# A change to a kernel

A Trainium2 kernel in Tile. Each change is traced through the code before it is run; then its result is given, and at the end why.

## The inputs

From the reference program:

~~~python
D_MODEL = 1024
BATCH = 1
SEQ = 512
DEPTH = 1
EPS = 1e-6
A_HEAD_DIM = 64
A_HEADS_PER_GROUP = 4
A_GROUPS = ((128, 1), (512, 4), (2048, 16))
A_HEADS = A_HEADS_PER_GROUP * len(A_GROUPS)
A_WIDTH = A_HEADS * A_HEAD_DIM
A_OUT = A_HEADS_PER_GROUP * A_HEAD_DIM
A_ROT_DIM = A_HEAD_DIM // 4
A_ROPE_THETA = 500000.0
B_HEADS = 8
B_NOPE = 64
B_ROPE = 32
B_QK = B_NOPE + B_ROPE
B_V = 64
B_Q_RANK = 512
B_KV_RANK = 256
B_ROPE_THETA = 10000.0
B_BLOCK = 128
B_OUT = B_HEADS * B_V
D_FF = 4 * D_MODEL
IN_A = 3 * A_WIDTH
IN_B = B_Q_RANK + B_KV_RANK + B_ROPE
IN_G = 2 * D_MODEL
IN_TOTAL = IN_A + IN_B + IN_G
CHUNK = 64
Q_BLOCK = 128
NEG_BIG = -1e30
EXP_CLIP = 60.0
D_MIX = D_MODEL
N_MIXERS = 4
GROUP_W = D_MIX // N_MIXERS
S5_CH = 16
S5_GROUPS = GROUP_W // S5_CH
S5_STATE = 64
S5_DT_MIN = 1e-3
S5_DT_MAX = 1e-1
HG_HEADS = 4
HG_DH = GROUP_W // HG_HEADS
FOX_HEADS = 4
FOX_DH = GROUP_W // FOX_HEADS
ML_HEADS = 4
ML_DH = GROUP_W // ML_HEADS
ML_CONV = 4
F32 = jnp.float32
def setup_inputs(seed=0):
    out = dict(first_inputs(seed))
    for name, value in second_inputs(seed + 1).items():
        if name != "x":
            out[name + "_2"] = value
    return out
def setup_inputs(seed=0):
    import zlib
    import numpy as np
    out = dict(_drawn_inputs(seed))
    spreads = {}
    factors = {'b_gate': 7.981,
     's5_lambda_re_2': 64.0,
     's5_c_re_2': 2.726,
     'mix_gain_2': 5.301,
     'ln_mix_pre_2': 3.481,
     'ln_mix_post_2': 4.694,
     'ln_ffn_pre_2': 4.369,
     'ln_ffn_post_2': 22.994,
     's5_b_re_2': 2.791,
     's5_b_im_2': 2.947,
     's5_c_im_2': 5.696}
    for name, (base, spread) in spreads.items():
        noise = np.random.default_rng([zlib.crc32(name.encode()), seed]).standard_normal(out[name].shape)
        drawn = base * np.exp(spread * noise) if base else spread * noise
        out[name] = jnp.asarray(drawn.astype(out[name].dtype))
    for name, factor in factors.items():
        out[name] = (out[name] * factor).astype(out[name].dtype)
    return out
~~~

## The kernel

This version passes the check below. Parts that the changes do not touch are left out, as marked.

~~~python
import math
from contextlib import ExitStack, contextmanager
import numpy as np
import concourse.bass as bass
import concourse.tile as tile
from concourse import mybir
from concourse._compat import with_exitstack
F32 = mybir.dt.float32
F32R = mybir.dt.float32r
BF16 = mybir.dt.bfloat16
U32 = mybir.dt.uint32
I32 = mybir.dt.int32
AF = mybir.ActivationFunctionType
OP = mybir.AluOpType
AX = mybir.AxisListType
D = 1024
T = 512
# ... lines 18 to 24 left out
def _units():
    u = {}
    qkv = {"q": 0, "k": 768, "v": 1536}
    def rows(k0, n):
        return [128 * (k0 + i) for i in range(n)]
    for g in range(3):
        for nm in ("q", "k", "v"):
            c = list(range(qkv[nm] + 256 * g, qkv[nm] + 256 * g + 256))
            if nm == "v" and g == 0:
                c += list(range(3072, 3104))
            for h, (k0, n) in enumerate(TMK[len(c)]):
# ... lines 36 to 46 stand in the diff
        u["oa", q] = ("w_o_a", rows(0, 2), list(range(512 * q, 512 * q + 512)))
    for q in range(4):
        u["ob", q] = ("w_o_b", rows(0, 4), list(range(256 * q, 256 * q + 256)))
    for m in range(8):
        u["out", m] = ("w_out", rows(0, 8), list(range(128 * m, 128 * m + 128)))
    for m in range(32):
        u["ff1", m] = ("w_ff1", rows(0, 8), list(range(128 * m, 128 * m + 128)))
    for m in range(8):
        for g, n in enumerate(FF1):
            u["ff2", m, g] = ("w_ff2", rows(sum(FF1[:g]), n), list(range(128 * m, 128 * m + 128)))
    for nm, c0 in (("s5u", 0), ("hq", 256), ("hf", 512), ("fq", 1280), ("fk", 1536), ("mq", 2052), ("mk", 2308)):
        for m in range(2):
            u[nm, m] = ("w_in_2", rows(0, 8), list(range(c0 + 128 * m, c0 + 128 * m + 128)))
    for nm, c0 in (("hi", 768), ("hg", 1024), ("fv", 1792), ("mv", 2564), ("mo", 2820)):
# ... lines 61 to 63 left out
        for h, (k0, n) in enumerate(TMK[len(c)]):
# ... lines 65 to 74 left out
UNITS = _units()
# ... lines 76 to 81 left out
PV = {}
# ... lines 83 to 149 left out
        c0 = c[0]
# ... lines 151 to 178 left out
def program(ctx: ExitStack, tc: tile.TileContext, A, out):
    nc = tc.nc
    PE, ACT, DVE, POOL = nc.tensor, nc.scalar, nc.vector, nc.gpsimd
    GLOBAL = {"xs": 16, "h": 8, "g": 18}
    WB = (3, 5)
    HEAD, TAIL = 3, 3
    cp = ctx.enter_context(tc.tile_pool(name="cst", bufs=1))
    wpool = ctx.enter_context(tc.tile_pool(name="w", bufs=1))
    gpool = ctx.enter_context(tc.tile_pool(name="glob", bufs=1))
    psum = ctx.enter_context(tc.tile_pool(name="ps", bufs=1, space=bass.MemoryType.PSUM))
    dram = ctx.enter_context(tc.tile_pool(name="scr", bufs=1, space=bass.MemoryType.DRAM))
# ... lines 190 to 192 left out
    def phase(name, **bufs):
        with ExitStack() as st:
            CTX.bufs = bufs
            for a, n in (("cp", "c"), ("sp", "s"), ("up", "u")):
                setattr(CTX, a, st.enter_context(tc.tile_pool(name=f"{n}_{name}", bufs=1, reuse_waits="tile")))
            yield
    def u(nm="u", dt=F32, tag="u"):
        if tag in GLOBAL:
            return gpool.tile([128, 512], dt, name=nm, tag=tag, bufs=GLOBAL[tag])
        return CTX.up.tile([128, 512], dt, name=nm, tag=tag, bufs=CTX.bufs[tag])
    def acc():
        return psum.tile([128, 512], F32, name="acc", tag="acc", bufs=4)
    def mps():
        return psum.tile([128, 512], F32, name="mps", tag="mps", bufs=2)
    def ops():
        return psum.tile([128, 512], F32, name="ops", tag="ops", bufs=2)
    def small(n, nm="s", bufs=8, p=128):
        return CTX.sp.tile([p, n], F32, name=nm, tag=f"s{nm}", bufs=bufs)
# ... lines 211 to 217 left out
    ident, ones, tri = (cv(n) for n in ("ident", "ones", "tri"))
    identb = cp.tile([128, 128], BF16, name="identb")
    def pvc(k, i=0, n=1):
        o, _ = PV[k]
        return pv[:, o + i:o + i + n]
# ... lines 223 to 243 left out
    def wunit(*key):
        return wload([key[0] if len(key) == 1 else key])[0]
    def ktiles(units, col=0, n=128):
        return [(hi[:, k, col:col + n], lo[:, k, col:col + n]) for hi, lo in units for k in range(hi.shape[1])]
    def wtile(keys, eng=DVE):
        return ktiles([wload([key], eng=eng)[0] for key in keys])
    def wrows(nm, n, eng=DVE):
        return ktiles([wload([(nm, h)], eng=eng)[0] for h in range(len(TMK[n]))], 0, n)
    def mm3(ps, w, x, first, last):
        PE.matmul(ps, lhsT=w[0], rhs=x[0], start=first, stop=False)
        PE.matmul(ps, lhsT=w[0], rhs=x[1], start=False, stop=False)
        PE.matmul(ps, lhsT=w[1], rhs=x[0], start=False, stop=last)
    def split(src, scale=None, tag="u", nm="sp"):
        hi, lo = u(nm + "h", F32R, tag=tag), u(nm + "l", F32R, tag=tag)
        if scale is None:
            ACT.copy(hi, src)
            DVE.tensor_tensor(lo, src, hi.bitcast(F32), op=OP.subtract)
        else:
            ACT.activation(hi, src, AF.Copy, scale=scale)
            DVE.scalar_tensor_tensor(lo, src, scale, hi.bitcast(F32), op0=OP.mult, op1=OP.subtract)
        return hi, lo
    def last_pe():
        return next(i for i in reversed(nc.cur_bb.bb.instructions) if i.engine == mybir.EngineType.PE)
    ALL = slice(0, T)
    HALF = (slice(0, 256), slice(256, 512))
    def lin(ps, w, xs, ts=ALL, ks=None):
        n = len(xs)
        for k in ks or range(n):
            mm3(ps, w[k], (xs[k][0][:, ts], xs[k][1][:, ts]), k == 0, k == n - 1)
    def lin_fm(xs, keys, eng=DVE):
        ps = acc()
        lin(ps, wtile(keys, eng), xs)
        return ps
    @contextmanager
    def in_order(engine):
        ins = nc.cur_bb.bb.instructions
        mark = ins[-1]
        yield
        start = next(k for k in reversed(range(len(ins))) if ins[k] is mark) + 1
        prev = None
        for i in [i for i in ins[start:] if i.engine == engine]:
            if prev is not None:
                tc.add_manual_dep(i, prev.name, mybir.DependencyInfo(
                    mybir.DependencyClass.NoSync, mybir.DependencyReason.DATA), reason="in order")
            prev = i
# ... lines 289 to 297 left out
    def layer(ms, keys, xs, sink, first=0, carry=None, last=0, post=None, nxt=None, early=0, late=None):
# ... lines 299 to 330 left out
        for i, m in enumerate(body):
# ... lines 332 to 334 left out
            else:
                ps = lin_fm(xs, keys(m), POOL if head and i < 2 else DVE)
            sink(m, ps, ALL)
        if tail:
            ws = {m: wtile(keys(m)) for m in tail}
            for m in tail:
                ps = acc()[:, 0:256]
                lin(ps, ws[m], xs, HALF[0])
                sink(m, ps, HALF[0])
            pss = {m: acc()[:, 0:256] for m in tail}
            woven([mm(pss[m], ws[m], k, HALF[1]) for m in tail for k in range(n)],
                  {3: lambda: post.sums(HALF[0]), 13: lambda: post.spread(HALF[0])})
# ... lines 347 to 352 stand in the diff
            wh, wl = w[k]
            xh, xl = pick(xs[k][0]), pick(xs[k][1])
            mm3(ps, (xh, xl), (wh[:, c0:c0 + n], wl[:, c0:c0 + n]), k == 0, k == K - 1)
    class SumSq:
        def __init__(self):
            self.t, self.seen, self.extra = None, set(), {}
        def add(self, src, ts=ALL, eng=None, keep=False):
            if self.t is None:
                self.t = gpool.tile([128, 512], F32, name="ss", tag="ss", bufs=3)
            n = (ts.start, ts.stop)
            if n == (0, T):
# ... lines 364 to 373 left out
                s = gpool.tile([128, 256], F32, name="sq", tag="sq", bufs=4)
# ... lines 375 to 400 left out
        DVE.tensor_scalar(t.bitcast(I32), xh.bitcast(I32), 1, None, op0=OP.logical_shift_right)
        DVE.tensor_scalar(dst.bitcast(I32), t.bitcast(I32), -1.0, 1597463007.0, op0=OP.mult, op1=OP.add)
        DVE.tensor_scalar(xh, xh, -0.5, None, op0=OP.mult)
        for _ in range(3):
# ... lines 405 to 407 left out
    def spread(r, n=4):
        ps = mps()
        for i in range(n):
            PE.matmul(ps[:, 128 * i:128 * i + 128], lhsT=r[:, i:i + 1].to_broadcast([128, 128]), rhs=ident,
                      start=True, stop=True)
        return ps
    class Post:
        def __init__(self, gk, old, new, pre=None):
            self.gk, self.old, self.new, self.pre, self.ss = gk, old, new, pre, SumSq()
            self.ys = [u("y", tag="h") for _ in range(8)]
        def sink(self, m, ps, ts, part=None):
# ... lines 419 to 424 left out
        def sums(self, ts):
            j0, n = ts.start // 128, (ts.stop - ts.start) // 128
# ... lines 427 to 437 left out
        def spread(self, ts):
            self.R = spread(self.r, 2)[:, 0:256]
# ... lines 440 to 462 left out
    class Pre:
        def __init__(self, gk):
            self.gk, self.ss = gk, SumSq()
            self.xs = [(u("xh", F32R, tag="xs"), u("xl", F32R, tag="xs")) for _ in range(KD)]
            self.r = cp.tile([128, 4], F32, name=f"r_{gk}")
            self.R = None
# ... lines 469 to 471 left out
        def low(self, h, k, ts):
            hi, lo = self.xs[k]
            DVE.scalar_tensor_tensor(lo[:, ts], h[:, ts], pvc(self.gk, k), hi.bitcast(F32)[:, ts],
                                     op0=OP.mult, op1=OP.subtract)
        def rows(self):
            self.R = u("R")
        def sums(self, ts):
            rsq(self.r[:, ts.start // 128:ts.stop // 128], self.ss.sums(ts=ts), D)
        def spread(self, ts):
            ACT.copy(self.R[:, ts], spread(self.r[:, ts.start // 128:ts.stop // 128], 2)[:, 0:256])
    def rope(X, tab, rot, eng):
        m, h = X.shape[0:2]
        half = rot // 2
        t = small(256, "rope", 2)[0:m]
        t1 = t[:, 0:h * rot].rearrange("p (h r) -> p h r", h=h)
        t2 = t[:, h * rot:2 * h * rot].rearrange("p (h r) -> p h r", h=h)
        b = lambda a: a[:, None, :].to_broadcast([m, h, a.shape[1]])
        eng.tensor_tensor(t1, X, b(tab[:, 0:rot]), op=OP.mult)
        eng.tensor_tensor(t2[:, :, 0:half], X[:, :, half:rot], b(tab[:, rot:rot + half]), op=OP.mult)
        eng.tensor_tensor(t2[:, :, half:rot], X[:, :, 0:half], b(tab[:, rot + half:2 * rot]), op=OP.mult)
        eng.tensor_tensor(X, t1, t2, op=OP.add)
    def tokpick(g, j):
        if g == 0:
            return lambda a: a[:, 128 * j:128 * j + 128]
        return lambda a: a[:, j:T:4]
    def mix1(new):
        H = [u("H", tag="h") for _ in range(KD)]
        ropes = CTX.cp.tile([128, nm_ - nr], F32, name="ropes")
        maskb = CTX.cp.tile([128, 768], BF16, name="maskb")
        def rp(k, i, n):
            o = COFF[k][0] - nr + i * n
            return ropes[:, o:o + n]
        xs = []
# ... lines 505 to 519 left out
        zs, ssz = [], [SumSq(), SumSq()]
# ... lines 521 to 530 left out
        def shpick(b):
            lo, hi = max(128 * b - 64, 0), min(128 * b + 64, T)
            return lambda a: a[:, lo:hi]
        picks = [tokpick(g, j) for g in range(2) for j in range(4)] + [shpick(b) for b in range(5)]
        rps = ssx.sums(picks)
        r_tm = CTX.cp.tile([128, 13], F32, name="r_tm")
# ... lines 537 to 539 left out
        RX = u("RX")
        ACT.copy(RX, spread(r_tm))
        zps = mps()
        for c in range(2):
            for j in range(4):
                PE.matmul(zps[:, 4 * c + j:4 * c + j + 1], lhsT=ssz[c].t[:, 128 * j:128 * j + 128],
                          rhs=ones[:, 0:1], start=True, stop=True)
        rho = CTX.cp.tile([128, 8], F32, name="rho")
        r2 = small(4, "r2", 1)
        DVE.tensor_tensor(r2, r_tm[:, 0:4], r_tm[:, 0:4], op=OP.mult)
        for c in range(2):
            q = rho[:, 4 * c:4 * c + 4]
# ... lines 552 to 803 stand in the diff
                ua = wunit("oa", m // 4)
            if m % 2 == 0:
                ub = wunit("ob", m // 2)
            pa, pb = acc(), acc()
            lin(pa, ktiles([ua], 128 * (m % 4)), OA)
            lin(pb, ktiles([ub], 128 * (m % 2)), OB)
            ta, tb = gates[m], gates[8 + m]
            DVE.scalar_tensor_tensor(ta, ta, 1.0, pa, op0=OP.add, op1=OP.mult)
            DVE.scalar_tensor_tensor(tb, tb, 1.0, pb, op0=OP.add, op1=OP.mult)
            POOL.tensor_tensor(ta, ta, tb, op=OP.add)
            mix.append(split(ta, 0.5, tag="g", nm="mx"))
        po = Post("norm_mix_post", A["xT"], new)
# ... lines 816 to 821 stand in the diff
        part = add_part(post)
        for g, n in enumerate(sizes):
            ms = list(range(n0, n0 + n))
            todo = [x for m in ms[lead:] for x in tiles(m)]
            layer(todo, lambda key: [key], xs, sink, first=0 if g else HEAD, carry=carry)
            lead = 1 if g + 1 < len(sizes) else 0
            layer([x for m in range(n0 + n, n0 + n + lead) for x in tiles(m)], lambda key: [key], xs, sink)
# ... lines 829 to 831 left out
            layer(list(range(8)), lambda m: [down(m, g)], [hid[m] for m in ms],
# ... lines 833 to 844 left out
    def ffn1(carry, old, new, between):
# ... lines 846 to 848 left out
        def sink(key, ps, ts):
# ... lines 850 to 852 left out
            hi, lo = (t[:, ts] for t in hid[m])
# ... lines 854 to 862 left out
        po = Post("norm_mlp_post", old, new, r2)
# ... lines 864 to 874 left out
    class S5:
# ... lines 876 to 944 left out
        def maps(self, hb):
# ... lines 946 to 991 left out
            ks = u("ks", tag="s5")
# ... lines 993 to 995 left out
            od, _ = P2OFF["d"]
# ... lines 997 to 1001 left out
            tv = self.TM[hb].rearrange("p (b x) -> p b x", b=4)
# ... lines 1003 to 1005 left out
        def tables(self):
# ... lines 1007 to 1017 left out
            for s_ in range(7):
                n = 1 << s_
                for hb in range(2):
                    src = [f(self.CT[c][hb])[:, :, 0:n] for c in range(2)]
                    dst = [f(self.CT[c][hb])[:, :, n:2 * n] for c in range(2)]
# ... lines 1023 to 1027 left out
    def mix2(carry, old, new, s5):
# ... lines 1029 to 1043 left out
        xs, rt, RX = pre.xs, pre.r, pre.R
# ... lines 1045 to 1051 left out
        DVE.tensor_scalar(rh, rt, 0.5, None, op0=OP.mult)
        with in_order(mybir.EngineType.PE):
            Y, NC = mixers2(xs, rt, rh, RX, first, s5, p2, pc, wglu, causal, hm, one256)
        po, nxt = Post("ln_mix_post_2", old, new), Pre("ln_ffn_pre_2")
# ... lines 1056 to 1058 left out
    def mixers2(xs, rt, rh, RX, first, s5, p2, pc, wglu, causal, hm, one256):
        def fm(nm, m, sink, eng=DVE):
            w, ps = wtile([(nm, m)], eng), acc()
            lin(ps, w, xs, ks=range(0, 4))
            yield
            lin(ps, w, xs, ks=range(4, 8))
            sink(m, ps)
            yield
        def tm(nm, sink, n=256, eng=DVE):
            us = wrows(nm, n, eng)
            for j in range(4):
                ps = acc()
# ... lines 1071 to 1083 stand in the diff
            return [i for i in ins[k + 1:] if i.engine == engine and i.opcode == "Activation"]
        def last(engine):
            return next(i for i in reversed(nc.cur_bb.bb.instructions) if i.engine == engine)
        def two(nm, tag="u"):
            ts = [u(nm, tag=tag), u(nm, tag=tag)]
            return ts, [ts[j // 2][:, 256 * (j % 2):256 * (j % 2) + 256] for j in range(4)]
        f4 = lambda a: a.rearrange("p (b c) -> p b c", b=4)
        hsl = lambda h: slice(64 * h, 64 * h + 64)
        ACTE = mybir.EngineType.Activation
        mark = last(ACTE)
# ... lines 1094 to 1100 left out
        def s5_in(hb):
# ... lines 1102 to 1108 left out
            C, S = s5.CT[0][hb], s5.CT[1][hb]
# ... lines 1110 to 1122 left out
            X = [u("s5x") for _ in range(2)]
# ... lines 1124 to 1208 left out
                end = CTX.sp.tile([128, 4], F32, name="end", tag="end", bufs=3)[:, 0:n]
# ... lines 1210 to 1215 left out
        G = CTX.cp.tile([128, 4, 12], F32, name="G")
        _, HV = two("hv", "g")
# ... lines 1218 to 1417 left out
        class Headnorm:
            def __init__(self, O, mul, extra, gi, nm):
                self.O, self.mul, self.extra, self.gi = O, mul, extra, gi
                self.res = [(u(nm + "h", F32R), u(nm + "l", F32R)) for _ in range(2)]
            def part(self, i):
                O = self.O[i]
# ... lines 1424 to 1548 left out
        cm = gates_2b()
# ... lines 1550 to 1552 left out
        po = [ops(), ops()]
# ... lines 1554 to 1576 left out
        HO, _ = two("ho", "h")
# ... lines 1578 to 1588 left out
        MO, _ = two("mo")
# ... lines 1590 to 1615 left out
        items = [(i, h) for i in range(4) for h in range(4)]
        P, PT, cpo, cfl = {}, {}, {}, {}
# ... lines 1618 to 1635 left out
    def ffn2(carry, old, new):
        pre = carry[1]
        pre.rows()
        R = pre.R
# ... lines 1640 to 1656 left out
        po = Post("ln_ffn_post_2", old, new, pre.r)
        groups(FF2, lambda m: [("gate", m), ("up", m)], pre.xs, sink, carry, lambda m, g: ("down", m, g), hid, po, None)
# ... lines 1659 to 1684 left out
~~~

## The check

Each version is built for the chip and then run in the instruction-level simulator with its race detector on. The run must end, and the outputs must be finite and agree with the reference within bounds. A version can fail by a data race, a semaphore race, a deadlock, NaN or inf, wrong values, a read of memory that it has not written, or a refusal by the build. The simulator fills memory that was never written with NaN and refuses most reads of bytes that still belong to an earlier tile. Tile gives a tile its slot at its first write; tiles of one tag take their slots in the order in which the code first writes them, while other ready work may be reordered; a deadlock over slots is found when the kernel is built.

## Change 1, to the kernel above

~~~diff
--- before.py
+++ after.py
@@ -36,11 +36,12 @@
                 u[f"A{nm}{g}", h] = ("w_in", rows(k0, n), c)
     for m in range(6):
         u["Bz", m] = ("w_in", rows(0, 8), list(range(2304 + 128 * m, 2432 + 128 * m)))
-    for hh in range(2):
-        for h in range(2):
-            u["uq", hh, h] = ("mla_w_uq", rows(2 * h, 2), list(range(384 * hh, 384 * hh + 384)))
-    for hh in range(2):
-        u["ukv", hh] = ("mla_w_ukv", rows(0, 2), list(range(512 * hh, 512 * hh + 512)))
+    heads = lambda hs, w, c0, n: [w * h + c0 + i for h in hs for i in range(n)]
+    u["uqr"] = ("mla_w_uq", rows(0, 4), heads(range(8), 96, 64, 32))
+    u["uv"] = ("mla_w_ukv", rows(0, 2), heads(range(8), 128, 64, 64))
+    for p in range(4):
+        u["uq", p] = ("mla_w_uq", rows(0, 4), heads((2 * p, 2 * p + 1), 96, 0, 64))
+        u["uk", p] = ("mla_w_ukv", rows(0, 2), heads((2 * p, 2 * p + 1), 128, 0, 64))
     for m in range(16):
         u["G", m] = ("w_in", rows(0, 8), list(range(3104 + 128 * m, 3232 + 128 * m)))
     for q in range(2):
@@ -347,6 +348,20 @@
             for m in tail:
                 sink(m, pss[m], HALF[1])
             post.apply(HALF[0], nxt)
+    class Fill:
+        def __init__(self):
+            self.plan, self.later = [], None
+        def __call__(self, n=1):
+            for _ in range(n):
+                f, self.later = self.later, None
+                while self.plan:
+                    self.later = next(self.plan[0], 0)
+                    if self.later != 0:
+                        break
+                    self.later = None
+                    self.plan.pop(0)
+                if f is not None:
+                    f()
     def lin_tm(ps, xs, pick, w, c0, n):
         K = len(xs)
         for k in range(K):
@@ -552,252 +567,8 @@
             DVE.tensor_tensor(q, zps[:, 4 * c:4 * c + 4], r2, op=OP.mult)
             rsq(q, q, (512, 256)[c])
             DVE.tensor_tensor(q, q, r_tm[:, 0:4], op=OP.mult)
-        OG = {}
-        scr = dram.tile([3, T, 8], F32, name="scr")
-        kpeT = u("kpeT")[0:32]
-        def proj_v(g):
-            us = wrows(f"Av{g}", 288 if g == 0 else 256)
-            nt = 5 if g == 0 else 4
-            n = 288 if g == 0 else 256
-            V = []
-            for j in range(nt):
-                ps = acc()
-                m = 64 if g == 0 and j in (0, 4) else 128
-                lin_tm(ps[0:m, 0:n], xs, shpick(j) if g == 0 else tokpick(g, j), us, 0, n)
-                if j % 2 == 0:
-                    vt = u("va", tag="g")
-                v = vt[:, 256 * (j % 2):256 * (j % 2) + 256]
-                rc = 8 + j if g == 0 else 4 + j
-                ACT.activation(v[0:m], ps[0:m, 0:256], AF.Copy, scale=r_tm[0:m, rc:rc + 1])
-                if g == 0:
-                    kp = small(32, "kp", 2)
-                    ACT.activation(kp[0:m], ps[0:m, 256:288], AF.Copy, scale=r_tm[0:m, rc:rc + 1])
-                    rope(kp[0:m, None, :], rp("ropeS", j, 64)[0:m], 32, POOL)
-                    tp = mps()
-                    PE.transpose(tp[0:32, 0:m], kp[0:m], ident[0:m, 0:m])
-                    t0 = max(128 * j - 64, 0)
-                    ACT.copy(kpeT[:, t0:t0 + m], tp[0:32, 0:m])
-                V.append(v)
-            return V
-        def proj_qk(g, nm):
-            us = wrows(f"A{nm}{g}", 256)
-            res = [u(f"{nm}T", tag="g"), u(f"{nm}T", tag="g")]
-            for jp in range(2):
-                tp = mps()
-                tpv = tp.rearrange("p (a j t) -> p a j t", a=2, j=2)
-                for jj in range(2):
-                    j = 2 * jp + jj
-                    ps = acc()
-                    lin_tm(ps[:, 0:256], xs, tokpick(g, j), us, 0, 256)
-                    if jj == 0:
-                        tt = u("tm")
-                    t = tt[:, 256 * jj:256 * jj + 256]
-                    ACT.activation(t, ps[:, 0:256], AF.Copy, scale=r_tm[:, 4 * (g > 0) + j:4 * (g > 0) + j + 1])
-                    rope(t.rearrange("p (h d) -> p h d", h=4)[:, :, 0:16], rp("ropeA", 4 * (g > 0) + j, 32), 16, POOL)
-                    for a in range(2):
-                        PE.transpose(tpv[:, a, jj, :], t[:, 128 * a:128 * a + 128], ident)
-                for a in range(2):
-                    dst = res[a][:, 256 * jp:256 * jp + 256]
-                    (ACT.copy if a == 0 else DVE.tensor_copy)(dst, tpv[:, a].rearrange("p j t -> p (j t)"))
-            return res
-        def attn_a(g, QT, KT, V):
-            st = small(32, "st", 3)
-            stv = st.rearrange("p (j e) -> p j e", j=4)
-            OG[g] = [u("og", tag="h"), u("og", tag="h")]
-            def blocks(j):
-                if g:
-                    return [(128 * j, 128, V[j])]
-                lo, hi = max(128 * j - 64, 0), min(128 * j + 192, T)
-                mid = 128 * j + 64
-                return [(lo, mid - lo, V[j]), (mid, hi - mid, V[j + 1])]
-            step = 1 if g == 0 else 2
-            for j0 in range(0, 4, step):
-                js = range(j0, j0 + step)
-                nb = len(blocks(j0))
-                W = sum(x[1] for x in blocks(j0))
-                mo = 256 * min(j0, 1) if g == 0 else 512 + 128 * (g - 1)
-                po = ops()
-                pov = po[:, 0:256 * step].rearrange("p (a j t) -> p a j t", a=2, j=step)
-                for e in range(2):
-                    rr = slice(64 * e, 64 * e + 64)
-                    S = acc()
-                    P = u("P")
-                    tp = mps()
-                    PT = u("PT")
-                    Sv, Pv = (x.rearrange("p (j a k) -> p j a k", j=step, a=2)[:, :, :, 0:W] for x in (S, P))
-                    tpv, PTv = (x.rearrange("p (j a b q) -> p j a b q", j=step, a=2, b=nb) for x in (tp, PT))
-                    for jj, j in enumerate(js):
-                        k0 = blocks(j)[0][0]
-                        for a in range(2):
-                            PE.matmul(Sv[:, jj, a], lhsT=QT[a][rr, 128 * j:128 * j + 128],
-                                      rhs=KT[a][rr, k0:k0 + W], start=True, stop=False)
-                            PE.matmul(Sv[:, jj, a], lhsT=identb, rhs=maskb[:, mo:mo + W], start=False, stop=True)
-                    nm = stv[:, j0:j0 + step, e:4:2]
-                    DVE.tensor_reduce(nm, Sv, axis=AX.X, op=OP.max)
-                    DVE.tensor_scalar(nm, nm, -0.125, None, op0=OP.mult)
-                    for jj, j in enumerate(js):
-                        for a in range(2):
-                            h = 2 * a + e
-                            ACT.activation(Pv[:, jj, a], Sv[:, jj, a], AF.Exp, scale=0.125,
-                                           bias=stv[:, j, h:h + 1], accum_out=stv[:, j, 4 + h:5 + h])
-                    for jj, j in enumerate(js):
-                        for a in range(2):
-                            for b, (c0, w, _) in enumerate(blocks(j)):
-                                o = c0 - blocks(j)[0][0]
-                                PE.transpose(tpv[0:w, jj, a, b], Pv[:, jj, a, o:o + w], ident)
-                    cpy = DVE.tensor_copy if e == 0 else ACT.copy
-                    if W == 128 * nb:
-                        cpy(PT, tp)
-                    else:
-                        for b, (c0, w, _) in enumerate(blocks(j0)):
-                            cpy(PTv[0:w, 0, :, b], tpv[0:w, 0, :, b])
-                    for jj, j in enumerate(js):
-                        for a in range(2):
-                            h = 2 * a + e
-                            for b, (c0, w, vt) in enumerate(blocks(j)):
-                                PE.matmul(pov[rr, a, jj], lhsT=vt[0:w, 64 * h:64 * h + 64],
-                                          rhs=PTv[0:w, jj, a, b], start=(b == 0), stop=(b == nb - 1))
-                for a in range(2):
-                    dst = OG[g][a]
-                    if g == 0:
-                        dst = dst[:, None, 128 * j0:128 * j0 + 128]
-                    else:
-                        dst = dst.rearrange("p (t j) -> p j t", j=4)[:, j0:j0 + step, :]
-                    (ACT.copy if a == 0 else DVE.tensor_copy)(dst, pov[:, a])
-            pat = "(j p) e -> p j e" if g == 0 else "(p j) e -> p j e"
-            nc.sync.dma_start(out=scr[g].rearrange(pat, j=4), in_=stv)
-        def combine_a():
-            sn = small(96, "sn", 1)
-            snv = sn.rearrange("p (g i e) -> p g i e", g=3, i=4)
-            for g in range(3):
-                nc.sync.dma_start(out=snv[:, g], in_=scr[g].rearrange("(i p) e -> p i e", p=128))
-            M = small(16, "cm", 1)
-            Mv = M.rearrange("p (i h) -> p i h", i=4)
-            w = small(48, "cw", 1)
-            wv = w.rearrange("p (g i h) -> p g i h", g=3, i=4)
-            w2 = small(48, "cw2", 1)
-            w2v = w2.rearrange("p (g i h) -> p g i h", g=3, i=4)
-            DVE.tensor_tensor(Mv, snv[:, 0, :, 0:4], snv[:, 1, :, 0:4], op=OP.min)
-            DVE.tensor_tensor(Mv, Mv, snv[:, 2, :, 0:4], op=OP.min)
-            for g in range(3):
-                DVE.tensor_tensor(wv[:, g], Mv, snv[:, g, :, 0:4], op=OP.subtract)
-            ACT.activation(w, w, AF.Exp)
-            for g in range(3):
-                DVE.tensor_tensor(w2v[:, g], wv[:, g], snv[:, g, :, 4:8], op=OP.mult)
-            DVE.tensor_tensor(Mv, w2v[:, 0], w2v[:, 1], op=OP.add)
-            DVE.tensor_tensor(Mv, Mv, w2v[:, 2], op=OP.add)
-            DVE.reciprocal(M, M)
-            for g in range(3):
-                DVE.tensor_tensor(wv[:, g], wv[:, g], Mv, op=OP.mult)
-            for a in range(2):
-                for g in range(3):
-                    ps = mps()
-                    for i in range(4):
-                        for e in range(2):
-                            h = 2 * a + e
-                            PE.matmul(ps[64 * e:64 * e + 64, 128 * i:128 * i + 128],
-                                      lhsT=wv[:, g, i, h:h + 1].to_broadcast([128, 64]),
-                                      rhs=ident, start=True, stop=True)
-                    DVE.tensor_tensor(OG[g][a], ps, OG[g][a], op=OP.mult)
-                    if g:
-                        POOL.tensor_tensor(OG[0][a], OG[0][a], OG[g][a], op=OP.add)
-        sB = 96 ** -0.5
-        def proj_b(hh):
-            uq = ktiles([wunit("uq", hh, h) for h in range(2)], 0, 384)
-            qT = [u("qT", tag="g") for _ in range(4)]
-            kT = [u("kT", tag="g") for _ in range(4)]
-            Vb = []
-            for j in range(4):
-                ps = acc()
-                lin_tm(ps[:, 0:384], zs[0:4], tokpick(0, j), uq, 0, 384)
-                t = u("tmb")[:, 0:384]
-                ACT.activation(t, ps[:, 0:384], AF.Copy, scale=rho[:, j:j + 1])
-                tv = t.rearrange("p (h d) -> p h d", h=4)
-                rope(tv[:, :, 64:96], rp("ropeB", j, 64), 32, DVE)
-                tp = mps()
-                for h in range(4):
-                    PE.transpose(tp[0:96, 128 * h:128 * h + 128], tv[:, h, :], ident)
-                for h in range(4):
-                    (ACT.copy if h % 2 else DVE.tensor_copy)(qT[h][0:96, 128 * j:128 * j + 128],
-                                                             tp[0:96, 128 * h:128 * h + 128])
-            ukv = ktiles([wunit("ukv", hh)], 0, 512)
-            for h in range(4):
-                POOL.tensor_copy(kT[h][64:96, :], kpeT)
-            for j in range(4):
-                ps = acc()
-                lin_tm(ps, zs[4:6], tokpick(0, j), ukv, 0, 512)
-                if j % 2 == 0:
-                    t2, v2 = u("tmk"), u("vb", tag="g")
-                t = t2[:, 256 * (j % 2):256 * (j % 2) + 256].rearrange("p (h d) -> p h d", h=4)
-                v = v2[:, 256 * (j % 2):256 * (j % 2) + 256].rearrange("p (h d) -> p h d", h=4)
-                pv_ = ps.rearrange("p (h d) -> p h d", h=4)
-                ACT.activation(t, pv_[:, :, 0:64], AF.Copy, scale=rho[:, 4 + j:5 + j])
-                DVE.tensor_scalar(v, pv_[:, :, 64:128], rho[:, 4 + j:5 + j], None, op0=OP.mult)
-                Vb.append(v)
-                tp = mps()
-                for h in range(4):
-                    PE.transpose(tp[0:64, 128 * h:128 * h + 128], t[:, h, :], ident)
-                for h in range(4):
-                    (ACT.copy if h % 2 else DVE.tensor_copy)(kT[h][0:64, 128 * j:128 * j + 128],
-                                                             tp[0:64, 128 * h:128 * h + 128])
-            return qT, kT, Vb
-        OB = []
-        def attn_b(qT, kT, Vb):
-            for a in range(2):
-                rl = small(8, "rl", 2)
-                po = ops()
-                for i in range(4):
-                    for e in range(2):
-                        h = 2 * a + e
-                        S = acc()
-                        PE.matmul(S, lhsT=qT[h][0:96, 128 * i:128 * i + 128], rhs=kT[h][0:96, :],
-                                  start=True, stop=True)
-                        mx = small(1, "mxb", 6)
-                        DVE.tensor_reduce(mx, S, axis=AX.X, op=OP.max)
-                        DVE.tensor_scalar(mx, mx, -sB, None, op0=OP.mult)
-                        P = u("P")
-                        ACT.activation(P, S, AF.Exp, scale=sB, bias=mx, accum_out=rl[:, 2 * i + e:2 * i + e + 1])
-                        tp = mps()
-                        for kt in range(4):
-                            PE.transpose(tp[:, 128 * kt:128 * kt + 128], P[:, 128 * kt:128 * kt + 128], ident)
-                        PT = u("PT")
-                        (ACT.copy if e else DVE.tensor_copy)(PT, tp)
-                        for kt in range(4):
-                            PE.matmul(po[64 * e:64 * e + 64, 128 * i:128 * i + 128], lhsT=Vb[kt][:, h, :],
-                                      rhs=PT[:, 128 * kt:128 * kt + 128], start=(kt == 0), stop=(kt == 3))
-                DVE.reciprocal(rl, rl)
-                lb = mps()
-                for i in range(4):
-                    for e in range(2):
-                        PE.matmul(lb[64 * e:64 * e + 64, 128 * i:128 * i + 128],
-                                  lhsT=rl[:, 2 * i + e:2 * i + e + 1].to_broadcast([128, 64]),
-                                  rhs=ident, start=True, stop=True)
-                ob = u("ob", tag="h")
-                ACT.copy(ob, lb)
-                DVE.tensor_tensor(ob, po, ob, op=OP.mult)
-                OB.append(ob)
-        for g in range(3):
-            V = proj_v(g)
-            Q = proj_qk(g, "q")
-            K = proj_qk(g, "k")
-            attn_a(g, Q, K, V)
-        mark = last_pe()
-        combine_a()
-        attn_b(*proj_b(0))
-        attn_b(*proj_b(1))
-        mark2 = last_pe()
-        hb = CTX.cp.tile([128, 16], F32, name="hb")
-        DVE.tensor_scalar(hb, pvc("b_gate", 0, 16), 0.5, None, op0=OP.mult)
-        gates = []
-        for m in range(16):
-            with tc.issue_after(mark if m < 8 else mark2):
-                ps = lin_fm(xs, [("G", m)])
-            gt = u("gt", tag="g")
-            DVE.tensor_tensor(gt, ps, RX, op=OP.mult)
-            ACT.activation(gt, gt, AF.Tanh, scale=0.5, bias=hb[:, m:m + 1])
-            gates.append(gt)
-        OA = [split(OG[0][a], nm="oa", tag="z") for a in range(2)]
-        OB = [split(o, nm="ob", tag="z") for o in OB]
+        with in_order(mybir.EngineType.PE):
+            gates, OA, OB = mixers1(xs, zs, r_tm, rho, RX, rp, maskb, shpick)
         mix = []
         for m in range(8):
             if m % 4 == 0:
@@ -816,6 +587,320 @@
         pre = Pre("norm_mlp_pre")
         layer(list(range(8)), lambda m: [("out", m)], mix, po.sink, last=TAIL, post=po, nxt=pre)
         return po, pre
+    def mixers1(xs, zs, r_tm, rho, RX, rp, maskb, shpick):
+        fill = Fill()
+        scr = dram.tile([3, T, 8], F32, name="scr")
+        kpeT = u("kpeT")[0:32]
+        QKV = {g: {} for g in range(3)}
+        def proj_v(g):
+            n = 288 if g == 0 else 256
+            us = wrows(f"Av{g}", n)
+            V = QKV[g]["v"] = []
+            for j in range(5 if g == 0 else 4):
+                ps = acc()
+                m = 64 if g == 0 and j in (0, 4) else 128
+                lin_tm(ps[0:m, 0:n], xs, shpick(j) if g == 0 else tokpick(g, j), us, 0, n)
+                if j % 2 == 0:
+                    vt = u("va", tag="g")
+                v = vt[:, 256 * (j % 2):256 * (j % 2) + 256]
+                rc = 8 + j if g == 0 else 4 + j
+                ACT.activation(v[0:m], ps[0:m, 0:256], AF.Copy, scale=r_tm[0:m, rc:rc + 1])
+                V.append(v)
+                turn = None
+                if g == 0:
+                    kp = small(32, "kp", 3)
+                    ACT.activation(kp[0:m], ps[0:m, 256:288], AF.Copy, scale=r_tm[0:m, rc:rc + 1])
+                    rope(kp[0:m, None, :], rp("ropeS", j, 64)[0:m], 32, POOL)
+                    def turn(kp=kp, m=m, t0=max(128 * j - 64, 0)):
+                        tp = mps()
+                        PE.transpose(tp[0:32, 0:m], kp[0:m], ident[0:m, 0:m])
+                        ACT.copy(kpeT[:, t0:t0 + m], tp[0:32, 0:m])
+                yield turn
+        def proj_qk(g, nm):
+            us = wrows(f"A{nm}{g}", 256)
+            res = QKV[g][nm] = [u(f"{nm}T", tag="g"), u(f"{nm}T", tag="g")]
+            tps = {}
+            for j in range(4):
+                ps = acc()
+                lin_tm(ps[:, 0:256], xs, tokpick(g, j), us, 0, 256)
+                if j % 2 == 0:
+                    tt = u("tm")
+                t = tt[:, 256 * (j % 2):256 * (j % 2) + 256]
+                ACT.activation(t, ps[:, 0:256], AF.Copy, scale=r_tm[:, 4 * (g > 0) + j:4 * (g > 0) + j + 1])
+                rope(t.rearrange("p (h d) -> p h d", h=4)[:, :, 0:16], rp("ropeA", 4 * (g > 0) + j, 32), 16, POOL)
+                def turn(j=j, t=t):
+                    if j % 2 == 0:
+                        tps[j] = mps().rearrange("p (a j t) -> p a j t", a=2, j=2)
+                    tpv = tps[j - j % 2]
+                    for a in range(2):
+                        PE.transpose(tpv[:, a, j % 2, :], t[:, 128 * a:128 * a + 128], ident)
+                    if j % 2:
+                        for a in range(2):
+                            dst = res[a][:, 128 * (j - 1):128 * (j + 1)]
+                            (ACT.copy if a == 0 else DVE.tensor_copy)(dst, tpv[:, a].rearrange("p j t -> p (j t)"))
+                yield turn
+        VB = [u("vb", tag="g") for _ in range(4)]
+        QR = [u("qr", tag="g") for _ in range(2)]
+        kT = [u("kT", tag="g") for _ in range(4)]
+        qT = {}
+        sB = 96 ** -0.5
+        rq = CTX.cp.tile([128, 4], F32, name="rq")
+        RK = u("RK")
+        def rows_b():
+            DVE.tensor_scalar(rq, rho[:, 0:4], sB, None, op0=OP.mult)
+            ACT.copy(RK, spread(rho[:, 4:8]))
+        def proj_qr():
+            us = ktiles([wunit("uqr")], 0, 256)
+            for j in range(4):
+                ps = acc()
+                lin_tm(ps[:, 0:256], zs[0:4], tokpick(0, j), us, 0, 256)
+                if j % 2 == 0:
+                    tt = u("tm")
+                t = tt[:, 256 * (j % 2):256 * (j % 2) + 256]
+                ACT.copy(t, ps[:, 0:256])
+                tv = t.rearrange("p (h d) -> p h d", h=8)
+                for hs in (slice(0, 4), slice(4, 8)):
+                    rope(tv[:, hs], rp("ropeB", j, 64), 32, POOL)
+                def turn(j=j, t=t):
+                    tp = mps()
+                    for a in range(2):
+                        PE.transpose(tp[:, 128 * a:128 * a + 128], t[:, 128 * a:128 * a + 128], ident)
+                    for a in range(2):
+                        (DVE.tensor_copy if a else ACT.copy)(QR[a][:, 128 * j:128 * j + 128],
+                                                             tp[:, 128 * a:128 * a + 128])
+                yield turn
+            for k in kT:
+                POOL.tensor_copy(k[64:96], kpeT)
+        def proj_vb():
+            us = ktiles([wunit("uv")], 0, 512)
+            for j in range(4):
+                ps = acc()
+                lin_tm(ps, zs[4:6], tokpick(0, j), us, 0, 512)
+                ACT.activation(VB[j], ps, AF.Copy, scale=rho[:, 4 + j:5 + j])
+                yield
+        def proj_pair(p):
+            w = wtile([("uq", p)])
+            ps = acc()
+            lin(ps, w, zs[0:4])
+            for e in range(2):
+                h = 2 * p + e
+                qT[h] = u("qT", tag="g")
+                ACT.copy(qT[h][0:64], ps[64 * e:64 * e + 64])
+                POOL.tensor_copy(qT[h][64:96], QR[h // 4][32 * (h % 4):32 * (h % 4) + 32])
+            yield
+            w = wtile([("uk", p)])
+            ps = acc()
+            lin(ps, w, zs[4:6])
+            for e in range(2):
+                rr = slice(64 * e, 64 * e + 64)
+                DVE.tensor_tensor(kT[2 * (p % 2) + e][0:64], ps[rr], RK[rr], op=OP.mult)
+            yield
+        OG = {(g, jp): u("og", tag="h") for g in range(3) for jp in range(2)}
+        st = [small(32, "st", 3) for _ in range(3)]
+        stv = [t.rearrange("p (j e) -> p j e", j=4) for t in st]
+        pos = {}
+        class ItemA:
+            def __init__(self, g, j0, e):
+                self.g, self.j0, self.e = g, j0, e
+                self.step = 2 if g else 1
+                self.js = range(j0, j0 + self.step)
+                self.nb = len(self.blocks(j0))
+                self.W = sum(x[1] for x in self.blocks(j0))
+            def blocks(self, j):
+                if self.g:
+                    return [(128 * j, 128, j)]
+                lo, hi = max(128 * j - 64, 0), min(128 * j + 192, T)
+                mid = 128 * j + 64
+                return [(lo, mid - lo, j), (mid, hi - mid, j + 1)]
+            def view(self, x, nb):
+                return x.rearrange("p (j a b q) -> p j a b q", j=self.step, a=2, b=nb)
+            def scores(self):
+                g, j0, e, W, step = self.g, self.j0, self.e, self.W, self.step
+                rr = slice(64 * e, 64 * e + 64)
+                mo = 256 * min(j0, 1) if g == 0 else 512 + 128 * (g - 1)
+                S, self.P = acc(), u("P")
+                Sv, Pv = (self.view(x, 1)[:, :, :, 0, 0:W] for x in (S, self.P))
+                for jj, j in enumerate(self.js):
+                    k0 = self.blocks(j)[0][0]
+                    for a in range(2):
+                        PE.matmul(Sv[:, jj, a], lhsT=QKV[g]["q"][a][rr, 128 * j:128 * j + 128],
+                                  rhs=QKV[g]["k"][a][rr, k0:k0 + W], start=True, stop=False)
+                        PE.matmul(Sv[:, jj, a], lhsT=identb, rhs=maskb[:, mo:mo + W], start=False, stop=True)
+                s = stv[g]
+                nm = s[:, j0:j0 + step, e:4:2]
+                DVE.tensor_reduce(nm, Sv, axis=AX.X, op=OP.max)
+                DVE.tensor_scalar(nm, nm, -0.125, None, op0=OP.mult)
+                for jj, j in enumerate(self.js):
+                    for a in range(2):
+                        h = 2 * a + e
+                        ACT.activation(Pv[:, jj, a], Sv[:, jj, a], AF.Exp, scale=0.125,
+                                       bias=s[:, j, h:h + 1], accum_out=s[:, j, 4 + h:5 + h])
+            def turn(self):
+                tp, self.PT = mps(), u("PT")
+                Pv = self.view(self.P, 1)
+                tpv, PTv = (self.view(x, self.nb) for x in (tp, self.PT))
+                for jj, j in enumerate(self.js):
+                    for a in range(2):
+                        for b, (c0, w, _) in enumerate(self.blocks(j)):
+                            o = c0 - self.blocks(j)[0][0]
+                            PE.transpose(tpv[0:w, jj, a, b], Pv[:, jj, a, 0, o:o + w], ident)
+                cpy = DVE.tensor_copy if self.e == 0 else ACT.copy
+                if self.W == 128 * self.nb:
+                    cpy(self.PT, tp)
+                else:
+                    for b, (c0, w, _) in enumerate(self.blocks(self.j0)):
+                        cpy(PTv[0:w, 0, :, b], tpv[0:w, 0, :, b])
+            def out(self):
+                g, jp, e = self.g, self.j0 // 2, self.e
+                if (g, jp) not in pos:
+                    pos[g, jp] = ops()
+                po = pos[g, jp].rearrange("p (j h d) -> p j h d", j=2, h=4)
+                PTv = self.view(self.PT, self.nb)
+                for jj, j in enumerate(self.js):
+                    for a in range(2):
+                        h = 2 * a + e
+                        for b, (c0, w, v) in enumerate(self.blocks(j)):
+                            PE.matmul(po[:, j % 2, h], lhsT=PTv[0:w, jj, a, b],
+                                      rhs=QKV[g]["v"][v][0:w, 64 * h:64 * h + 64], start=(b == 0),
+                                      stop=(b == self.nb - 1))
+                if e and self.js[-1] % 2:
+                    (ACT.copy if jp else DVE.tensor_copy)(OG[g, jp], pos[g, jp])
+                    if jp:
+                        pat = "(j p) e -> p j e" if g == 0 else "(p j) e -> p j e"
+                        nc.sync.dma_start(out=scr[g].rearrange(pat, j=4), in_=stv[g])
+        def weights_a():
+            half_unit = lambda nm: gpool.tile([128, 256], F32, name=nm, tag="sq", bufs=4)
+            sn, cw = half_unit("sn")[:, 0:192], half_unit("cw")
+            s5_ = sn.rearrange("p (o i g e) -> p o i g e", o=2, i=4, g=3)
+            for o, pat in enumerate(("(i p) e -> p i e", "(p i) e -> p i e")):
+                for g in range(3):
+                    nc.sync.dma_start(out=s5_[:, o, :, g], in_=scr[g].rearrange(pat, i=4))
+            sv = sn.rearrange("p (x g e) -> p x g e", x=8, g=3)
+            M = cw[:, 0:32].rearrange("p (x h) -> p x h", x=8)
+            w, w2 = (cw[:, c:c + 96].rearrange("p (x g h) -> p x g h", x=8, g=3) for c in (32, 128))
+            DVE.tensor_tensor(M, sv[:, :, 0, 0:4], sv[:, :, 1, 0:4], op=OP.min)
+            DVE.tensor_tensor(M, M, sv[:, :, 2, 0:4], op=OP.min)
+            for g in range(3):
+                DVE.tensor_tensor(w[:, :, g], M, sv[:, :, g, 0:4], op=OP.subtract)
+            ACT.activation(w, w, AF.Exp)
+            DVE.tensor_tensor(w2, w, sv[:, :, :, 4:8], op=OP.mult)
+            DVE.tensor_tensor(M, w2[:, :, 0], w2[:, :, 1], op=OP.add)
+            DVE.tensor_tensor(M, M, w2[:, :, 2], op=OP.add)
+            DVE.reciprocal(M, M)
+            for g in range(3):
+                DVE.tensor_tensor(w[:, :, g], w[:, :, g], M, op=OP.mult)
+            for (g, jp), o in OG.items():
+                x = 4 * (g > 0) + 2 * jp
+                ov = o.rearrange("p (j h d) -> p j h d", j=2, h=4)
+                DVE.tensor_tensor(ov, ov, w[:, x:x + 2, g, :, None].to_broadcast([128, 2, 4, 64]), op=OP.mult)
+        OA = []
+        def combine_a():
+            for a in range(2):
+                ps = acc()
+                for g in range(3):
+                    for j in range(4):
+                        dst = ps[:, 128 * j:128 * j + 128] if g == 0 else ps[:, j:T:4]
+                        PE.matmul(dst, lhsT=OG[g, j // 2][:, 256 * (j % 2) + 128 * a:256 * (j % 2) + 128 * a + 128],
+                                  rhs=ident, start=(g == 0 and j == 0), stop=(g == 2 and j == 3))
+                OA.append(split(ps, nm="oa", tag="g"))
+        OB, rls = [], {}
+        class ItemB:
+            def __init__(self, p, i, e):
+                self.p, self.i, self.e = p, i, e
+            def scores(self):
+                p, i, e = self.p, self.i, self.e
+                if i == 0 and e == 0:
+                    rls[p] = small(8, "rl", 2)
+                S = acc()
+                PE.matmul(S, lhsT=qT[2 * p + e][0:96, 128 * i:128 * i + 128], rhs=kT[2 * (p % 2) + e][0:96],
+                          start=True, stop=True)
+                mx = small(1, "mxb", 6)
+                DVE.tensor_reduce(mx, S, axis=AX.X, op=OP.max)
+                DVE.tensor_scalar(mx, mx, rq[:, i:i + 1], -1.0, op0=OP.mult, op1=OP.mult)
+                self.P = u("P")
+                ACT.activation(self.P, S, AF.Exp, scale=rq[:, i:i + 1], bias=mx,
+                               accum_out=rls[p][:, 2 * i + e:2 * i + e + 1])
+            def turn(self):
+                tp, self.PT = mps(), u("PT")
+                for kt in range(4):
+                    PE.transpose(tp[:, 128 * kt:128 * kt + 128], self.P[:, 128 * kt:128 * kt + 128], ident)
+                (ACT.copy if self.e else DVE.tensor_copy)(self.PT, tp)
+            def out(self):
+                p, i, e = self.p, self.i, self.e
+                if i == 0 and e == 0:
+                    pos["b", p] = ops()
+                po, h = pos["b", p], 2 * p + e
+                for kt in range(4):
+                    PE.matmul(po[:, 128 * i + 64 * e:128 * i + 64 * e + 64],
+                              lhsT=self.PT[:, 128 * kt:128 * kt + 128], rhs=VB[kt][:, 64 * h:64 * h + 64],
+                              start=(kt == 0), stop=(kt == 3))
+                if i == 3 and e == 1:
+                    rl, o = rls[p], u("ob")
+                    DVE.reciprocal(rl, rl)
+                    v = lambda x: x.rearrange("p (x d) -> p x d", d=64)
+                    DVE.tensor_tensor(v(o), v(po), rl[:, :, None].to_broadcast([128, 8, 64]), op=OP.mult)
+                    ends.append(lambda: self.end(o))
+            def end(self, o):
+                tp = mps()
+                for i in range(4):
+                    PE.transpose(tp[:, 128 * i:128 * i + 128], o[:, 128 * i:128 * i + 128], ident)
+                OB.append(split(tp, nm="ob", tag="h"))
+        hb = CTX.cp.tile([128, 16], F32, name="hb")
+        DVE.tensor_scalar(hb, pvc("b_gate", 0, 16), 0.5, None, op0=OP.mult)
+        gates = {}
+        def gate(m, tag):
+            w, ps = wtile([("G", m)]), acc()
+            lin(ps, w, xs, ks=range(0, 4))
+            yield
+            lin(ps, w, xs, ks=range(4, 8))
+            gt = gates[m] = u("gt", tag=tag)
+            DVE.tensor_tensor(gt, ps, RX, op=OP.mult)
+            ACT.activation(gt, gt, AF.Tanh, scale=0.5, bias=hb[:, m:m + 1])
+            yield
+        order = [0, 8, 1, 9, 2, 10, 3, 11, 4, 12, 5, 13, 6, 14, 7, 15]
+        for g in range(3):
+            fill.plan.extend([proj_v(g), proj_qk(g, "q"), proj_qk(g, "k")])
+        fill.plan.extend([proj_qr(), proj_vb(), proj_pair(0)] + [gate(m, "g") for m in order[0:2]])
+        fill(14)
+        rows_b()
+        items = [ItemA(0, j, e) for j in range(4) for e in range(2)]
+        items += [ItemA(g, j, e) for g in (1, 2) for j in (0, 2) for e in range(2)]
+        items += [ItemB(p, i, e) for p in range(4) for i in range(4) for e in range(2)]
+        fills = [2, 1, 2, 1, 2, 1, 2, 1] + [3] * 4 + [4, 4, 3, 3]
+        fills += [0] * 32
+        ends = []
+        turned = outed = 0
+        for n in range(len(items) + 4):
+            if n < len(items):
+                if n >= 16 and (n - 16) % 8 == 0:
+                    p = (n - 16) // 8
+                    if p < 3:
+                        fill.plan.append(proj_pair(p + 1))
+                    else:
+                        fill.plan.extend(gate(m, "z") for m in order[2:14])
+                if n == 16:
+                    weights_a()
+                items[n].scores()
+                fill(fills[n] if n < 16 else 1 if n % 8 in (1, 3) or n >= 40 and n % 2 else 0)
+            if n == 24:
+                combine_a()
+            lag = 1 if n < 16 else 2
+            while turned < len(items) and turned <= n - lag:
+                items[turned].turn()
+                turned += 1
+            todo, ends[:] = ends[:], []
+            for f in todo:
+                f()
+            while outed < turned and outed <= n - lag - 1:
+                items[outed].out()
+                outed += 1
+        fill(2)
+        for f in ends:
+            f()
+        fill.plan.extend(gate(m, "g") for m in order[14:16])
+        while fill.plan:
+            fill()
+        return gates, OA, OB
     def groups(sizes, tiles, xs, sink, carry, down, hid, post, nxt, between=()):
         n0 = 0
         lead = 0
@@ -1071,13 +1156,8 @@
                 lin_tm(ps[:, 0:n], xs, tokpick(0, j), us, 0, n)
                 sink(j, ps)
                 yield
-        plan = []
-        def fill(n=1):
-            for _ in range(n):
-                while plan:
-                    if next(plan[0], 0) is None:
-                        break
-                    plan.pop(0)
+        fill = Fill()
+        plan = fill.plan
         def traced(engine, since):
             ins = nc.cur_bb.bb.instructions
             k = next(k for k in reversed(range(len(ins))) if ins[k] is since)
~~~

### Trace

1. Hunks in order.
 - `_units`: the keys "uq" and "ukv" become "uqr", "uv", ("uq", p), ("uk", p), with columns picked per head.
 - `Fill`: a plan of generators plus one deferred closure, `self.later`.
 - `mix1`: the projection and attention code goes out. `mixers1` is called under `in_order(PE)`.
 - `mixers1`: tags "g" (18 slots), "h" (8), "z", "u", "sq" (4); PSUM tags acc 4, mps 2, ops 2; the DRAM tile `scr` [3, T, 8]; a software-pipelined loop over `items`.
 - `mixers2`: its local `fill` becomes `Fill()`.

2. New weight columns. "uqr" takes 96h+64..96h+95, 256 columns. "uv" takes 128h+64.., 512 columns. ("uq", p) takes two heads of 64, which is 128 columns. These match `ktiles(..., 0, 256)`, `ktiles(..., 0, 512)` and the default n=128 of `wtile`. `wload` is left out, so its handling of split column lists cannot be checked.

3. `Fill`. Each call stores the next yielded value, then runs the previous closure, so a `turn` is traced one chunk late. `fill(14)` covers proj_v(0) (5 chunks), q0 (4), k0 (4) and the first chunk of proj_v(1). That 14th call runs the last turn of k0, so Q and K of group 0 are complete before item 0.
 The fills at n=0..7 total 12. Eleven finish group 1, and the 12th runs the last turn of k1 before item 8. Through n=11 the total is 24, and the 24th runs the last turn of k2 before item 12. Closed by `f, self.later = self.later, None` and `f()`.

4. Operand legality. `ACT.copy(qT[h][0:64], ps[64 * e:64 * e + 64])` reads PSUM and writes SBUF with start partitions 64 and 0. `POOL.tensor_copy(qT[h][64:96], QR[...])` has SBUF on both sides, as GpSimd requires. The `kT` product reads `ps[rr]` and `RK[rr]` at equal start partitions, only one of them in PSUM. Nothing here is illegal.

5. Could `combine_a` lose sums with one `start` per bank? The first matmul (g=0, j=0) clears the bank's bits. The other g=0 blocks find clear bits and overwrite. The columns `j:T:4` of g=1 and g=2 then find set bits and add. The Trainium skill's PSUM page gives exactly this: a matmul without `first_mm` overwrites where the bit is clear and adds where it is set. Closed by `start=(g == 0 and j == 0)`.

6. Could tag "g" deadlock? At n=25 the live tiles are `QR[1]`, kT 4, VB 4, two gates, qT of pair 1 (2) and OA 4, 17 in all. The first qT of pair 2 takes the slot left, and the second must then wait for the scores of item 30, which free a pair 1 tile. No PE instruction between n=25 and n=31 reads pair 2's qT, and its held `ps` is one of four acc slots. The queue reaches item 31, so no cycle shows. In `mix`, at m=6 the tiles are OA 4, gates 7 and 15, and mix 14, which is 20. Mix 6 waits for the OA matmuls of m=7, which do not need it. No cycle there either.

7. The item pipeline by index. `items` holds group 0 at 0..7, group 1 at 8..11, group 2 at 12..15, and B items at 16..47. Item 14 is (g=2, j0=2, e=0) and item 15 is (g=2, j0=2, e=1).
 - n=0: scores(0), no turn, no out.
 - n=9, lag 1: `turned <= 8` and `outed <= 7`, so turn(8) and out(7).
 - n=15, lag 1: scores(15), turn(14), out(13).
 - n=16, lag 2: `turned <= 14` and `outed <= 13`, so there is no new turn and no new out.
 - n=17: turn(15), out(14).
 - n=18: turn(16), out(15).

8. Who writes `scr[2]`? Only `out`, under `if e and self.js[-1] % 2:` and `if jp:`, with `nc.sync.dma_start(out=scr[g].rearrange(pat, j=4), in_=stv[g])`. For g=2 this means jp=1 and e=1, which is item 15, traced at n=18. The same branch makes the only plain write of `OG[2, 1]`: `(ACT.copy if jp else DVE.tensor_copy)(OG[g, jp], pos[g, jp])`.

9. When does `weights_a` read them? The call is `if n == 16: weights_a()`, placed before `items[n].scores()` in that trip. At that point `outed` is 14 (items 0..13). Does any earlier line drain items 14 and 15? The only out loop is the one at the bottom of the trip, and the trip n=15 stopped at item 13. No flush stands between.

10. The first consequence is in DRAM. `nc.sync.dma_start(out=s5_[:, o, :, g], in_=scr[g].rearrange(pat, i=4))` with g=2 reads all rows of `scr[2]` before any instruction has written them. The dependency tracking goes by traced accesses, so a later DMA into `scr[2]` becomes a write after this read and cannot be moved ahead of it. The bytes are unwritten on every schedule and would come back as NaN.

11. The second consequence is in SBUF. The last loop of `weights_a` does `DVE.tensor_tensor(ov, ov, ...)` for every key of `OG`, including (2, 1). That instruction reads `OG[2, 1]` and is also its first write. Its "h" slot holds nothing of its own yet, and the "h" slots were used by the `H` tiles before. This is a read of a tile never written. Out(15) at n=18 would then overwrite the tile with unscaled values. Only `OG[2, 1]` is affected: `OG[2, 0]` is written by item 13 at n=15.

12. Could the old code have the same order? There `combine_a()` followed all three `attn_a` calls, so every `scr` write was traced first. The lag change at n=16 merely adds a trip; lag 1 would also leave out(14) and out(15) after the call.

13. Remaining places. `combine_a` at n=24 follows out(15), so only its data is damaged. In "h", OG 6 plus OB pair 0 (2) is 8, and later OB tiles follow the OG release after n=24. The "u" and "z" buffer counts of this phase are left out. The `mixers2` hunk keeps the list name `plan = fill.plan`.

14. Weighing. The slot stalls of step 6 close. Steps 10 and 11 hold on every schedule, since they come from trace order and not from timing. The expected failure is the read of never-written memory, `scr[2]` and `OG[2, 1]`, in `weights_a`. NaN and unscaled values would only be its later effects.

Verdict before the run: it reads memory that it has not written, or goes out of bounds (chance of passing: 4 in 100).

### Result

The version produced NaN or inf.

~~~text
NonfiniteError: scr_556 has 4096 nan elements, 100%
~~~

## Trying a fix

Steps 8 to 10 found this fault. In `scr_556`, the tile `scr` of shape [3, T, 8], 4096 elements are the 512 by 8 of one group, so 100% NaN fits `scr[2]`, read at n=16. A repair must trace `weights_a()` after item 15's `out`, at n=18, and before `combine_a` at n=24.

~~~diff
--- before.py
+++ after.py
@@ -879,5 +879,5 @@
                     else:
                         fill.plan.extend(gate(m, "z") for m in order[2:14])
-                if n == 16:
+                if n == 19:
                     weights_a()
                 items[n].scores()
~~~

At the start of trip 19 `outed` is 16, so all three stores into `scr` and all six writes of `OG` are traced, and the loads and the scaling depend on them. `combine_a` still follows at n=24. No PE instruction moves, and no tag gains a tile, so a new slot deadlock is unlikely. The remaining risk is a second fault hidden by the NaN, such as wrong values or the left-out users of `plan`. Chance of passing: 82 in 100.

The patched version passed the check.

The pass confirms that the NaN read is gone and that the outputs agree with the reference; the patched version was not run on a chip. The patch cures the fault, and also gives `OG[2, 1]` its plain write before the scaling. It keeps the rest of the change and gives up only the early place of `weights_a()`, now in trip 19 and still five trips ahead of `combine_a()`.

## Why change 1 failed

The rule is that of trace order: a traced read sees only writes traced before it, so a producer that is traced later becomes a write after the read and no schedule can mend it. It follows from the dependency tracking over traced accesses.

Before the change, `combine_a()` stood after the loop of three complete `attn_a` calls, which protected these lines. In the lagged loop, a trip number no longer says which `out` calls are done.

A chip would compute wrong values too: stale DRAM would feed the weights, and `OG[2, 1]` would be overwritten unscaled.

The trace in hindsight. Steps 7 to 10 decided the case and hold.

Step 14 is false in "NaN and unscaled values would only be its later effects": NaN in `scr` is what the check reported, as step 10 itself foresaw. The verdict therefore named the right mechanism but not the kind of failure that the check reported.

Step 11's second fault, `OG[2, 1]` scaled before its first plain write, is real by the code but not named by the message; the patched version lacks it. The patched version keeps the weight columns, `combine_a` and the tag counts of steps 2, 5 and 6, so these pass the check there. Steps 2 and 13 left `wload` and the "u" and "z" counts open, and the patched version passes with them as they are.

To carry over. When straight-line code becomes a lagged item loop, compute at each call placed by trip number which stages of each item have already been traced, and check that the stage that writes each tile or DRAM slice the call reads is among them.
